# A change to a kernel

A Trainium2 kernel in Tile for eight cores. Each change is traced through the code before it is run; then its result is given, and at the end why.

## The inputs

From the reference program:

~~~python
D_MODEL = 2048
BATCH = 1
SEQ = 256
DEPTH = 1
CHUNK = 64
NORM_EPS = 1e-6
RWKV_HEAD_DIM = 64
RWKV_HEADS = D_MODEL // RWKV_HEAD_DIM
RWKV_DECAY_LORA = 96
RWKV_AAA_LORA = 96
RWKV_GATE_LORA = 256
RWKV_GN_EPS = 64e-5
GDN_HEAD_DIM = 128
GDN_HEADS = D_MODEL // GDN_HEAD_DIM
GDN_CONV = 4
D_FF = -(-8 * D_MODEL // (3 * 256)) * 256
RWKV_SPLITS = (D_MODEL, D_MODEL, D_MODEL, RWKV_DECAY_LORA, RWKV_AAA_LORA, RWKV_GATE_LORA)
RWKV_COLS = sum(RWKV_SPLITS)
IN_SPLITS = (RWKV_COLS, 3 * D_MODEL, D_MODEL, GDN_HEADS, GDN_HEADS, D_MODEL, D_MODEL)
IN_COLS = sum(IN_SPLITS)
kernel_name = 'hybrid_rwkv7_gdn_sandwich_block'
_drawn_inputs = setup_float32
def setup_float32(seed: int = 0) -> dict:
    key = jax.random.key(0)
    ks = jax.random.split(key, 26)
    L, D = DEPTH, D_MODEL
    nrm = lambda kk, shape, s: s * jax.random.normal(kk, shape, jnp.float32)
    gain = lambda kk, shape: 1.0 + nrm(kk, shape, 0.05)
    dt = jnp.exp(jax.random.uniform(ks[21], (L, GDN_HEADS), jnp.float32, math.log(1e-3), math.log(1e-1)))
    return {
        'x': nrm(ks[0], (BATCH, SEQ, D), 1.0),
        'norm_mix_pre': gain(ks[1], (L, D)),
        'norm_mix_post': gain(ks[2], (L, D)),
        'norm_ffn_pre': gain(ks[3], (L, D)),
        'norm_ffn_post': gain(ks[4], (L, D)),
        'w_in': nrm(ks[5], (L, D, IN_COLS), D ** -0.5),
        'rwkv_mix': jax.random.uniform(ks[6], (L, RWKV_COLS), jnp.float32),
        'rwkv_w0': jnp.linspace(-5.0, 1.0, D, dtype=jnp.float32)[None, :] + nrm(ks[7], (L, D), 0.1),
        'rwkv_w2': nrm(ks[8], (L, RWKV_DECAY_LORA, D), 0.1 * RWKV_DECAY_LORA ** -0.5),
        'rwkv_a0': nrm(ks[9], (L, D), 0.1),
        'rwkv_a2': nrm(ks[10], (L, RWKV_AAA_LORA, D), 0.1 * RWKV_AAA_LORA ** -0.5),
        'rwkv_g2': nrm(ks[11], (L, RWKV_GATE_LORA, D), RWKV_GATE_LORA ** -0.5),
        'rwkv_k_k': 0.85 + nrm(ks[12], (L, D), 0.05),
        'rwkv_k_a': gain(ks[13], (L, D)),
        'rwkv_r_k': nrm(ks[14], (L, RWKV_HEADS, RWKV_HEAD_DIM), 0.1),
        'rwkv_ln_w': gain(ks[15], (L, D)),
        'rwkv_ln_b': nrm(ks[16], (L, D), 0.02),
        'gdn_conv_w': nrm(ks[17], (L, GDN_CONV, 3 * D), GDN_CONV ** -0.5),
        'gdn_a_log': jnp.log(jax.random.uniform(ks[18], (L, GDN_HEADS), jnp.float32, 1.0, 16.0)),
        'gdn_dt_bias': dt + jnp.log(-jnp.expm1(-dt)),
        'gdn_norm_w': gain(ks[19], (L, GDN_HEAD_DIM)),
        'w_out': nrm(ks[20], (L, D, D), D ** -0.5),
        'ffn_w_gate': nrm(ks[22], (L, D, D_FF), D ** -0.5),
        'ffn_w_up': nrm(ks[23], (L, D, D_FF), D ** -0.5),
        'ffn_w_down': nrm(ks[24], (L, D_FF, D), D_FF ** -0.5),
    }
def setup_float32(seed=0):
    import zlib
    import numpy as np
    out = dict(_drawn_inputs(seed))
    spreads = {}
    factors = {'rwkv_w2': 8.0, 'rwkv_k_k': 4.411, 'rwkv_ln_b': 5.102}
    for name, (base, spread) in spreads.items():
        noise = np.random.default_rng([zlib.crc32(name.encode()), seed]).standard_normal(out[name].shape)
        drawn = base * np.exp(spread * noise) if base else spread * noise
        out[name] = jnp.asarray(drawn.astype(out[name].dtype))
    for name, factor in factors.items():
        out[name] = (out[name] * factor).astype(out[name].dtype)
    return out
def setup_inputs():
    return {k: jnp.asarray(v).astype(jnp.bfloat16) for k, v in setup_float32(0).items()}
~~~

## The kernel

This version passes the check below. Parts that the changes do not touch are left out, as marked.

~~~python
import numpy as np
import ml_dtypes
import concourse.bass as bass
from concourse import mybir
from concourse.kernels.custom_comms import mesh
BF = mybir.dt.bfloat16
F32 = mybir.dt.float32
U16 = mybir.dt.uint16
A = mybir.ActivationFunctionType
M = mybir.AluOpType
AXL = mybir.AxisListType
G8 = [list(range(8))]
AX = ("core_a", "core_b", "hbm")
D = 2048
KC = 16
# ... lines 16 to 25 left out
def _tables():
# ... lines 27 to 30 left out
    t["le"] = (p <= f)
    t["lt"] = (p < f)
    t["gt"] = (p > f)
# ... lines 34 to 36 left out
    t["l1"] = t["u1"].T
# ... lines 38 to 45 left out
def kernel(tc, ins, outs):
    nc = tc.nc
    V, S, P, T = nc.vector, nc.scalar, nc.gpsimd, nc.tensor
    SP = nc.sync
    pid_s = nc.sync.partition_id()
    pid_p = nc.gpsimd.partition_id()
    w_in = ins["w_in"][0].rearrange("(k p) c -> p k c", p=128)
    from contextlib import ExitStack
    with ExitStack() as es:
        cp = es.enter_context(tc.sbuf_pool(name="const", bufs=1))
# ... lines 56 to 68 stand in the diff
            return pm.tile([128, 512], F32, name="sm", tag="sm")
        es_rec = ExitStack()
        cur = [es_rec.enter_context(tc.sbuf_pool(name="rec", bufs=1))]
        def sb(shape, dt, name, tag=None, bufs=None):
            return cur[0].tile(shape, dt, name=name, tag=tag or name, bufs=bufs)
        def fl(ap):
            n = len(ap.shape)
            if n == 3:
                return ap.rearrange("p a b -> p (a b)")
            if n == 4:
                return ap.rearrange("p a b c -> p (a b c)")
            return ap
        def run(*gens):
            gens = list(gens)
            while gens:
                for g in list(gens):
                    try:
                        next(g)
                    except StopIteration:
                        gens.remove(g)
        st_ = {}
        BG = []
        def pump(n=1):
            for _ in range(n):
                for g in list(BG):
                    if next(g, StopIteration) is StopIteration:
                        BG.remove(g)
        def chain(*gens):
            for g in gens:
                yield from g
# ... lines 99 to 101 left out
        mk = cp.tile([128, len(names), 128], BF, name="mk")
# ... lines 103 to 107 left out
        epst = cp.tile([128, 2], F32, name="epst")
# ... lines 109 to 114 left out
        MK = {n: mk[:, i, :] for i, n in enumerate(names)}
        identf, trif = mf[:, 0, :], mf[:, 1, :]
        wlo = wp.tile([128, KC, 60], BF, name="wlo")
        xn = sb([128, KC, 256], BF, "xn")
# ... lines 119 to 123 left out
        Nn = sb([128, 12, 128], BF, "Nn")
        T0 = sb([128, 12, 128], BF, "Ti")
        Y0 = sb([128, 12, 128], BF, "Yi")
# ... lines 127 to 132 left out
        def wtile(name):
            wtile.n += 1
            return wp.tile([128, KC, 256], BF, name=name, tag="w%d" % ((wtile.n - 1) % 7))
        wtile.n = 0
        def wload(name, c0, w=None):
            if w is None:
# ... lines 139 to 141 left out
        def rsq(src, n, scale, eps, name, dt=F32):
            t = sb([128, n], F32, name + "_t")
            V.tensor_scalar(t[:], src, scale, eps, M.mult, M.add)
# ... lines 145 to 147 left out
        def rsqA(src, n, scale, eps, name):
            t = sb([128, n], F32, name + "_t")
            S.activation(t[:], src, A.Sqrt, scale=scale, bias=eps)
# ... lines 151 to 155 left out
        cc_lo = es_lo.enter_context(tc.collective(replica_groups=G8, shared_outs=[lall[:]], sems=1))
        with tc.manual_schedule():
# ... lines 158 to 163 left out
            actw = cp.tile([128, 1], F32, name="actw")
            S.activation(actw[:], vecA[:, 0:1], A.Tanh)
            S.dma_start(out=fl(mk[:]), in_=tab[:, :])
# ... lines 167 to 170 left out
            S.dma_start(out=fl(mf[:]), in_=tabf[:, :])
# ... lines 172 to 177 left out
            P.memset(epst[:, 0:1], 64e-5)
            P.memset(epst[:, 1:2], 4e-6)
            P.dma_start(out=agb[:, 0, :], in_=ins["gdn_a_log"][0:1, :].to_broadcast([128, 2]))
            P.dma_start(out=agb[:, 1, :], in_=ins["gdn_dt_bias"][0:1, :].to_broadcast([128, 2]))
# ... lines 182 to 189 left out
            V.tensor_tensor_reduce(fl(xn[:, 8:16, :]), x_tm[:, 0, :], x_tm[:, 0, :], 1.0, 0.0, M.mult, M.add, xss[:, 0:1])
            S.activation(fl(xn[:, 0:8, :]), x_tm[:, 1, :], A.Square, accum_out=xss[:, 1:2])
# ... lines 192 to 198 left out
            r1 = [rsq(xss[:, 0:1], 1, 1.0 / D, 1e-6, "r10")]
            V.tensor_copy(vecA[:], trp[:, 0:16])
            r1.append(rsq(xss[:, 1:2], 1, 1.0 / D, 1e-6, "r11"))
            for hf in range(2):
                for tt in range(2):
# ... lines 204 to 210 stand in the diff
                    T.transpose(tps[q][:, kk * 256 + tt * 128:kk * 256 + (tt + 1) * 128], x_tm[:, tt, k * 128:(k + 1) * 128], ident)
            for k in range(16):
                src = tps[k // 4][:, (k % 4) * 256:(k % 4 + 1) * 256]
                if k // 4 in (1, 3):
                    S.activation(xn[:, k, :], src, A.Identity, scale=vecA[:, k:k + 1])
                else:
                    V.tensor_scalar(xn[:, k, :], src, vecA[:, k:k + 1], None, M.mult)
# ... lines 218 to 221 left out
            for tt in range(2):
                for k in range(KC):
                    T.matmul(lops[:, tt * 60:(tt + 1) * 60], xn[:, k, tt * 128:(tt + 1) * 128], wlo[:, k, :], start=k == 0, stop=k == KC - 1)
# ... lines 225 to 236 left out
            for t_ in (T0, Y0):
                P.tensor_copy(t_[:], ident.unsqueeze(1).to_broadcast([128, 12, 128]))
            P.memset(Nn[:], 0.0)
            MM = sb([128, 2, 4, 2, 2, 128], BF, "MM", tag="xm")
            MKT = MM[:, 0]
            MBT = MM[:, 1]
            P.memset(MM[:], 0.0)
            for g in range(2):
                P.tensor_copy(RZ[g][:].rearrange("p l q t -> p (l q) t"), ident.unsqueeze(1).to_broadcast([128, 20, 128]))
            P.dma_start(out=w13[:, 0, :], in_=ins["norm_mix_post"][0:1, :].to_broadcast([128, 256]))
            P.dma_start(out=w13[:, 1, :], in_=ins["norm_ffn_post"][0:1, :].to_broadcast([128, 256]))
            P.dma_start(out=w13[:, 2, :], in_=ins["norm_ffn_pre"][0:1, bass.ds(pid_p * 256, 256)].to_broadcast([128, 256]))
# ... lines 249 to 251 left out
        def proj_g(res, w, c0=0, m0=128, m1=128, c1=128, step=8):
            pp = proj_ps()
            res.append(pp)
            n = 0
            for m, (c, w_) in enumerate(((c0, m0), (c1, m1))):
                for k in range(KC):
                    T.matmul(pp[0:w_, m * 256:(m + 1) * 256], w[:, k, c:c + w_], xn[:, k, :], start=k == 0, stop=k == KC - 1)
                    n += 1
                    if n % step == 0:
                        yield
        def proj(w, c0=0, m0=128, m1=128, c1=128):
            res = []
            for _ in proj_g(res, w, c0, m0, m1, c1):
                pump()
            return res[0]
        def shiftmix(out, src, np_, mc, oc):
            S.activation(out[0:np_, :], src[0:np_, :], A.Identity, scale=oc[0:np_])
            V.scalar_tensor_tensor(out[0:np_, 1:256], src[0:np_, 0:255], mc[0:np_], out[0:np_, 1:256], M.mult, M.add)
        def shiftmix2(dst, src, i0, di):
            for j in range(2):
                S.activation(dst[:, j, :], src[:, j * 256:(j + 1) * 256], A.Identity, scale=omm[:, i0 + di * j:i0 + di * j + 1])
            for j in range(2):
                V.scalar_tensor_tensor(dst[:, j, 1:256], src[:, j * 256:j * 256 + 255], vec[:, i0 + di * j:i0 + di * j + 1], dst[:, j, 1:256], M.mult, M.add)
        def col(i, src=None):
            return (src or vec)[:, i:i + 1]
# ... lines 277 to 282 left out
        cc = es_cc.enter_context(tc.collective(replica_groups=G8, shared_outs=[t[:] for l in (mall, ssa, hwall, ss2a) for t in l], sems=8))
        sems_a = list(cc.sems)
        def ag(dst, src, cc=cc, sems=sems_a):
            s_ = sems.pop(0)
            cc.remote_dma_broadcast_einops(dst, src, remote_sem=s_, repeat="R p f -> S p R f")
            cc.wait_inc(s_, 16, acquire=[dst])
# ... lines 289 to 296 left out
        wz = wload("wz", 6592 + 6144)
        wga = wload("wga", 14816)
        wgb = wload("wgb", 14816 + 2048)
        be = sb([128, 2, 2], F32, "be")
        S.activation(be[:], ba[:, :, 0:2], A.Tanh, scale=0.5)
        V.tensor_scalar(be[:], be[:], 0.5, 0.5, M.mult, M.add)
# ... lines 303 to 307 left out
        V.tensor_tensor(zz[:], ba[:, :, 2:4], agb[:, 1:2, :].to_broadcast([128, 2, 2]), M.add)
# ... lines 309 to 315 left out
        S.activation(ez[:], ez[:], A.Ln, bias=1.0)
        V.scalar_tensor_tensor(zz[:], zz[:], 0.0, ez[:], M.max, M.add)
        gg = sb([128, 2, 2], F32, "gg")
        V.scalar_tensor_tensor(gg[:], zz[:], -1.0, ea[:].unsqueeze(1).to_broadcast([128, 2, 2]), M.mult, M.mult)
# ... lines 320 to 326 left out
        def gproj(g, w):
            res = []
# ... lines 329 to 332 left out
        def conv(g, nm):
# ... lines 334 to 337 left out
            t_ = sb([128, 512], BF, "tsil", bufs=2)
# ... lines 339 to 396 left out
        S.activation(th[:], th[:], A.Identity, bias=1.0)
        cum = sb([128, 4, 128], F32, "cum")
        V.tensor_tensor_scan(fl(cum[:]), fl(rst[:]), th[:], 0.0, M.mult, M.add)
        cumc = sb([128, 4, 129], F32, "cumc", tag="f2b")
        V.tensor_tensor(cumc[:, :, 1:129], cum[:], cum[:, :, 63:64].to_broadcast([128, 4, 128]), M.subtract)
        V.tensor_scalar(cumc[:, :, 0:1], cum[:, :, 63:64], -1.0, None, M.mult)
        ep = sb([128, 4, 129], BF, "ep")
        S.activation(ep[:], cumc[:], A.Exp, scale=CDEC)
        em = sb([128, 4, 128], BF, "em")
        S.activation(em[:], cumc[:, :, 1:129], A.Exp, scale=-CDEC)
# ... lines 407 to 409 left out
        V.tensor_tensor(scl[:].unsqueeze(2), cv4[:, :, 0, 128:129], cu4[:, :, 1, 63:64], M.add)
        S.activation(scl[:], scl[:], A.Exp, scale=CDEC)
        run(gproj(2, wgv))
# ... lines 413 to 422 left out
        def gdn_scores():
            smq = sm_ps()
            for i, t_ in enumerate((q2, k2)):
                sq_ = sb([128, 2, 256], BF, "sqg", tag="sqg", bufs=2)
                V.tensor_tensor(sq_[:], t_[:], t_[:], M.mult)
# ... lines 428 to 433 left out
            yield
# ... lines 435 to 438 left out
            GB = sc_ps()
            T.matmul(GB[:].rearrange("p (q t) -> p q t", q=4), ident, MK["neg"].unsqueeze(1).to_broadcast([128, 4, 128]), start=True, stop=False, skip_group_check=True)
            for c in range(2):
                for h in range(2):
                    q = c * 2 + h
                    T.matmul(GB[:, q * 128:(q + 1) * 128], gg[:, c, h:h + 1].to_broadcast([128, 128]), trif, start=False, stop=q == 3, skip_group_check=True)
            ngc = sb([128, 4], F32, "ngc")
            V.tensor_scalar(ngc[:], gc[:], -1.0, None, M.mult)
            dTi = st_["dTi"] = sb([128, 4, 128], BF, "dTi")
            for q in range(4):
                S.activation(dTi[:, q, :], GB[:, q * 128:(q + 1) * 128], A.Exp, bias=ngc[:, q:q + 1])
            for h in range(2):
                S.activation(kds[:, h:h + 1], GB[:, h * 128 + 127:h * 128 + 128], A.Exp, bias=ngc[:, h:h + 1])
            S.activation(egc[:], gc[:], A.Exp)
            V.scalar_tensor_tensor(nbeg[:], egc[:, 2:4], -1.0, be[:, 1, :], M.mult, M.mult)
            yield
            for i, (src, dst) in ((1, (k2, kh)), (0, (q2, qh))):
                bp = sc_ps()
                for h in range(2):
                    for tt in range(2):
                        o = h * 2 + tt
                        T.matmul(bp[:, o * 128:(o + 1) * 128], (rgk if i else rgq)[:, o:o + 1].to_broadcast([128, 128]), ident, start=True, stop=True)
                V.tensor_tensor(fl(dst[:]), fl(src[:]), bp[:], M.mult)
                yield
            bbp = sc_ps()
            for h in range(2):
                for c in range(2):
                    T.matmul(bbp[:, (h * 2 + c) * 128:(h * 2 + c + 1) * 128], beb[:, c, h:h + 1].to_broadcast([128, 128]), ident, start=True, stop=True)
            kb = sb([128, 2, 256], BF, "kb", tag="kk_")
            V.tensor_tensor(fl(kb[:]), fl(kh[:]), bbp[:], M.mult)
            yield
            pat = sc_ps()
            for c in range(2):
                for h in range(2):
                    q = c * 2 + h
                    cs = slice(c * 128, (c + 1) * 128)
                    T.matmul(pat[:, q * 128:(q + 1) * 128], kh[:, h, cs], kb[:, h, cs], start=True, stop=True)
            NT = sb([128, 4, 128], BF, "NT")
            V.scalar_tensor_tensor(fl(NT[:]), pat[:], -1.0, fl(dTi[:]), M.mult, M.mult)
            yield
# ... lines 479 to 482 left out
            V.copy_predicated(Nn[:, 8:12, :], MK["gt"].unsqueeze(1).to_broadcast([128, 4, 128]).bitcast(U16), tn4)
            V.copy_predicated(Y0[:, 8:12, :], MK["u1"].unsqueeze(1).to_broadcast([128, 4, 128]).bitcast(U16), NT[:])
            V.copy_predicated(T0[:, 8:12, :], MK["l1"].unsqueeze(1).to_broadcast([128, 4, 128]).bitcast(U16), Nn[:, 8:12, :])
            yield
        def gdn_tok():
            pqk = sc_ps()
            for c in range(2):
                for h in range(2):
                    q = c * 2 + h
                    cs = slice(c * 128, (c + 1) * 128)
                    T.matmul(pqk[:, q * 128:(q + 1) * 128], kh[:, h, cs], qh[:, h, cs], start=True, stop=True)
            dTi = st_["dTi"]
            V.tensor_tensor(fl(QK[:]), pqk[:], fl(dTi[:]), M.mult)
            yield
# ... lines 497 to 502 left out
                T.transpose(tgv[:, (4 + h) * 128:(5 + h) * 128], kh[:, h, 0:128], ident)
            for q in range(4):
                S.activation(Xb[:, q, :], tgv[:, q * 128:(q + 1) * 128], A.Identity, scale=beh[:, q // 2, q % 2:q % 2 + 1])
            for h in range(2):
# ... lines 507 to 512 stand in the diff
                def half(ap, w):
                    return ap.rearrange("p (n w b) -> p n w b", w=2, b=b)[:, :, w, :]
                def half4(ap, w):
                    return ap.rearrange("p q (n w b) -> p q n w b", w=2, b=b)[:, :, :, w, :]
# ... lines 517 to 531 stand in the diff
                if g == 0:
                    S.activation(half4(Tc, 0), ps4(p2), A.Identity)
                else:
                    V.tensor_copy(half4(Tc, 0), ps4(p2))
# ... lines 536 to 548 stand in the diff
            yield
        run(gdn_scores())
        BG += [levels(2), gdn_tok()]
        pk = proj(wk)
        k_ = sb([128, 2, 256], BF, "k_")
# ... lines 554 to 558 left out
        for j in range(2):
            V.tensor_scalar(kk_[:, j, :], k_[:, j, :], col(KK + j, nvec), None, M.mult)
        sqk = sb([128, 2, 256], BF, "sqk", tag="sqg", bufs=2)
        for j in range(2):
            S.activation(sqk[:, j, :], k_[:, j, :], A.Square, scale=col(KK + j))
# ... lines 564 to 570 left out
        V.tensor_copy(rne[:], rn[:].unsqueeze(2).to_broadcast([128, 8, 64]))
        trc = tr_ps()
        T.transpose(trc[:, 0:21], rowsC[:], idt[0:21, 0:21])
        vecC = cp.tile([128, 21], F32, name="vecC")
        S.activation(vecC[:], trc[:, 0:21], A.Identity)
        LNW, LNB, GNW = 0, 2, 20
        wff = vecC[:, 4:20]
        rnb = sc_ps()
        for tt in range(2):
            for j in range(2):
                o = (tt * 2 + j) * 2
                T.matmul(rnb[:, (j * 2 + tt) * 128:(j * 2 + tt + 1) * 128], fl(rne[:, o:o + 2, :]), ident,
                         start=True, stop=True)
        kkh = sb([128, 4, 128], BF, "kkh")
        V.tensor_tensor(fl(kkh[:]), fl(kk_[:]), rnb[:], M.mult)
        RA = sb([128, 2, 2, 2, 128], BF, "RA")
        r4 = r_[:].rearrange("p j (c t) -> p (j c) t", c=2)
        RAv = RA[:].rearrange("p j c w t -> p (j c) w t")
        V.tensor_tensor(RAv[:, :, 1, :], kkh[:], ep[:, :, 0:128], M.mult)
        Bt_ = sb([128, 2, 2, 128], BF, "Bt_")
        Bv = Bt_[:].rearrange("p j c t -> p (j c) t")
# ... lines 592 to 595 left out
        for j in range(2):
            S.activation(kf[:, j, :], an[:, j, :], A.Identity, scale=col(KA + j, nvec), bias=col(KA + j, omm))
        V.tensor_tensor(kf[:], kf[:], k_[:], M.mult)
        Kt_ = sb([128, 2, 2, 128], BF, "Kt_")
        V.tensor_tensor(Kt_[:].rearrange("p j c t -> p (j c) t"), kf[:].rearrange("p j (c t) -> p (j c) t", c=2), em[:], M.mult)
# ... lines 601 to 641 stand in the diff
            pv = res[0]
            v_ = sb([128, 2, 256], BF, "v_")
            shiftmix2(v_, pv[:], MIX + 2, 3)
            tv = tr_ps()
            for c in range(2):
                for j in range(2):
                    T.transpose(tv[:, (c * 2 + j) * 128:(c * 2 + j + 1) * 128], v_[:, j, c * 128:(c + 1) * 128], ident)
            Vt = st_["Vt"] = sb([128, 2, 256], BF, "Vt")
            S.activation(fl(Vt[:]), tv[:, 0:512], A.Identity)
            yield
            tk = tr_ps()
            for i, t_ in enumerate((Kt_, Bt_)):
                for j in range(2):
                    T.transpose(tk[:, (i * 2 + j) * 128:(i * 2 + j + 1) * 128], t_[:, j, 0, :], ident)
# ... lines 656 to 696 stand in the diff
                for h2 in range(2):
                    h = j * 2 + h2
                    T.matmul(xp[:, h * 64:(h + 1) * 64], MKT[:, h, c, 1, :], Vt[:, c, h * 64:(h + 1) * 64], start=c == 0, stop=True, skip_group_check=True)
            Xs = sb([128, 256], BF, "Xs", bufs=2)
# ... lines 701 to 708 stand in the diff
                for h2 in range(2):
                    h = j * 2 + h2
                    hs = slice(h * 64, (h + 1) * 64)
                    T.matmul(yp[:, hs], MKT[:, h, c, 0, :], Vt[:, c, hs], start=c == 0 and h == 0, stop=False, skip_group_check=True)
            for h in range(4):
                T.matmul(up[:, h * 64:(h + 1) * 64], Y0[:, c * 4 + h, :], Xs[:, h * 64:(h + 1) * 64], start=True, stop=True)
            U_ = sb([128, 256], BF, "U_", bufs=2)
            S.activation(U_[:], up[:, 0:256], A.Identity)
            yield
            for h in range(4):
                hs = slice(h * 64, (h + 1) * 64)
                T.matmul(yp[:, hs], MBT[:, h, c, 0, :], U_[:, hs], start=False, stop=True, skip_group_check=True)
            bs = sb([128, 4, 6], F32, "bs", bufs=2)
            st = sb([128, 4, 2], F32, "st", bufs=2)
            for h in range(4):
                V.bn_stats(bs[:, h, :], yp[:, h * 64:(h + 1) * 64])
            for h in range(4):
                V.bn_aggr(st[:, h, :], bs[:, h, :])
            rs = rsqA(st[:, :, 1], 4, 1.0, epst[:, 0:1], "gn%d" % c)
# ... lines 728 to 734 stand in the diff
                    T.matmul(sps[:, js], KBt[:, 1, js], U_[:, js], start=False, stop=True)
                for j in range(2):
                    V.scalar_tensor_tensor(S0p[:, j, :], sps[:, j * 128:(j + 1) * 128], scl[:, j:j + 1], MK["blk"], M.mult, M.mult)
            yield
            yn = sb([128, 4, 64], BF, "yn", bufs=2)
            V.tensor_tensor(yn[:], yc[:], rs[:].unsqueeze(2).to_broadcast([128, 4, 64]), M.mult)
            ty = tr_ps()
            for j in range(2):
                T.transpose(ty[:, j * 128:(j + 1) * 128], fl(yn[:])[:, j * 128:(j + 1) * 128], ident)
            cs = slice(c * 128, (c + 1) * 128)
            if c == 0:
                warm = sm_ps()
                for _ in range(9):
                    T.matmul(warm[:, 0:256], ident, fl(yn[:]), start=True, stop=True)
            V.tensor_tensor(ya[:, :, cs], ty[:, 0:256].rearrange("p (j t) -> p j t", j=2), og[:, :, cs], M.mult)
            V.tensor_tensor(mx[:, c], ya[:, :, cs], yb[:, :, cs], M.add)
            yield
        Sg = sb([128, 2, 128], BF, "Sg")
        mx = kp.tile([128, 2, 2, 128], BF, name="mx")
        hgn = cp.tile([128, 1], F32, name="hgn")
        V.tensor_scalar(hgn[:], vecC[:, GNW:GNW + 1], 0.5, None, M.mult)
        yb = sb([128, 2, 256], BF, "yb")
        def gd_out(c):
# ... lines 758 to 764 stand in the diff
                    T.matmul(wps[:, 256 + h * 128:256 + (h + 1) * 128], qh[:, h, 128:256], Sg[:, h, :], start=True, stop=True)
                X1 = sb([128, 2, 128], BF, "X1")
                for h in range(2):
                    V.scalar_tensor_tensor(X1[:, h, :], wps[:, h * 128:(h + 1) * 128], nbeg[:, h:h + 1], Xb[:, 2 + h, :], M.mult, M.add)
                o1b = sb([128, 2, 128], F32, "o1b")
                for h in range(2):
# ... lines 771 to 788 stand in the diff
            if c == 0:
                V.tensor_copy(fl(O[:]), op[:, 0:256])
            else:
                V.tensor_tensor(fl(O[:]), op[:, 0:256], fl(o1b[:]), M.add)
            oss = sb([128, 2], F32, "oss", bufs=2)
# ... lines 794 to 796 left out
            yield
            ro = rsq(oss[:], 2, 1.0 / 128, 1e-6, "ro%d" % c)
            On = sb([128, 2, 128], BF, "On", bufs=2)
            for h in range(2):
                V.tensor_scalar(On[:, h, :], O[:, h, :], ro[:, h:h + 1], None, M.mult)
            to = tr_ps()
            for h in range(2):
                T.transpose(to[:, h * 128:(h + 1) * 128], On[:, h, :], ident)
# ... lines 805 to 812 stand in the diff
        wg = []
        for i in range(6):
            n = 128 if i < 5 else 64
            gt_ = wp.tile([128, KC, 256], BF, name="wgu%d" % i, tag="w%d" % ((i + 3) % 7))
            SP.dma_start(out=gt_[:, :, 0:n], in_=ins["ffn_w_gate"][0].rearrange("(k p) c -> p k c", p=128)[:, :, i * 128:i * 128 + n])
# ... lines 818 to 829 stand in the diff
        def wout(c):
            yop = proj_ps()
            for k in range(KC):
                T.matmul(yop[:, 0:256], mall[c][:, k // 2, (k % 2) * 128:(k % 2 + 1) * 128], wo[:, k, :], start=k == 0, stop=k == KC - 1)
            ssl = kp.tile([128, 1], F32, name="ssl%d" % c)
            S.activation(jk2[:], yop[:, 0:256], A.Square, accum_out=ssl[:])
            ag(ssa[c][:], ssl[:])
            if c == 0:
                V.tensor_tensor(ywb[:], yop[:, 0:256], w13[:, 0, :], M.mult)
                ag(hwall[0][:], ywb[:])
# ... lines 840 to 850 stand in the diff
        E_ = mybir.EngineType
        with tc.manual_schedule(engines={E_.PE, E_.DVE, E_.Activation, E_.Pool}):
            send_mx(0)
            wout(0)
            run(g1)
            send_mx(1)
        es_rec.close()
        cur[0] = es.enter_context(tc.sbuf_pool(name="post", bufs=1, reuse_waits="tile"))
# ... lines 859 to 864 left out
        hx0 = sb([128, KC, 128], BF, "hx0")
# ... lines 866 to 870 left out
        def total(src, nm, eps):
            t_ = sb([128, 1], F32, nm)
            V.tensor_reduce(t_[:], src[:].rearrange("p r t -> p t r"), AXL.X, M.add)
            if eps is None:
                return rsqA(t_[:], 1, 1.0 / D, epst[:, 1:2], nm + "r")
            return rsq(t_[:], 1, 1.0 / D, eps, nm + "r")
        def bcast(r):
            bp = sm_ps()
            T.matmul(bp[:, 0:128], r[:, 0:1].to_broadcast([128, 128]), identf, start=True, stop=True)
            return bp
        ra = [None, None]
        def h_mm(b):
            hp = sc_ps()
            for kk in range(4):
                k = b * 4 + kk
                T.matmul(hp[:, kk * 128:(kk + 1) * 128], xt0[:, k * 128:(k + 1) * 128], ident, start=True, stop=False)
                T.matmul(hp[:, kk * 128:(kk + 1) * 128], hwall[0][:, k // 2, (k % 2) * 128:(k % 2 + 1) * 128], dra[:], start=False, stop=True)
            V.tensor_tensor(hx0[:, b * 4:b * 4 + 4, :], hp[:].rearrange("p (k t) -> p k t", k=4),
                            wff[:, b * 4:b * 4 + 4].unsqueeze(2).to_broadcast([128, 4, 128]), M.mult)
        def resid(c):
            V.scalar_tensor_tensor(htm[:, c, :], htm[:, c, :], ra[c][:, 0:1], xo[:, c, :], M.mult, M.add)
# ... lines 892 to 894 left out
        def hsend1():
# ... lines 896 to 899 left out
            V.tensor_copy(fl(hw1[:]), th_[:, 0:256])
            ag(hwall[1][:], fl(hw1[:]))
# ... lines 902 to 905 left out
        def ffn_mm(c, i0, i1, fp=None, o=0):
            fp = fp or proj_ps()
            for ii, i in enumerate(range(i0, i1), o):
                for m in range(2 if i < 5 else 1):
                    for k in range(KC):
                        T.matmul(fp[:, (ii * 2 + m) * 128:(ii * 2 + m + 1) * 128], wg[i][:, k, m * 128:(m + 1) * 128],
                                 hx0[:, k, :] if c == 0 else hwall[1][:, k // 2, (k % 2) * 128:(k % 2 + 1) * 128],
                                 start=k == 0, stop=k == KC - 1)
            return fp
        def ffn_h0():
            fp = proj_ps()
# ... lines 917 to 920 left out
            for b in range(4):
# ... lines 922 to 925 left out
                for k in range(b * 4, b * 4 + 4):
                    for ii in range(2):
                        for m in range(2):
                            T.matmul(fp[:, (ii * 2 + m) * 128:(ii * 2 + m + 1) * 128], wg[ii][:, k, m * 128:(m + 1) * 128], hx0[:, k, :],
                                     start=k == 0 and ii == 0 and m == 0, stop=k == KC - 1, skip_group_check=True)
            return fp
        def ffn_act(c, i0, i1, fp):
            gu = sb([128, 2, 2, 128], BF, "gu", bufs=2)
            gth = sb([128, 2, 128], BF, "gth", bufs=2)
            nf = min(i1, 5) - i0
            V.tensor_tensor(gu[:, 0:nf], fp[:, 0:nf * 256].rearrange("p (i m t) -> p i m t", m=2, t=128),
                            rbb[c][:].unsqueeze(1).unsqueeze(1).to_broadcast([128, nf, 2, 128]), M.mult)
# ... lines 938 to 941 left out
            def act(pp_, a, b):
                S.activation(gth[0:pp_, a:b], gu[0:pp_, a:b, 0, :], A.Tanh, scale=0.5)
                V.scalar_tensor_tensor(gth[0:pp_, a:b], gth[0:pp_, a:b], 1.0, gu[0:pp_, a:b, 0, :], M.add, M.mult)
# ... lines 945 to 948 left out
        def down_mm(c):
            dp = sc_ps()
            seq = [(r, i) for i in range(5) for r in range(8)] + [(r, 5) for r in range(8)]
            for n_, (r, i) in enumerate(seq):
                np_ = 128 if i < 5 else 64
                hh, wd_, ii = (hpc[c], wdA, i) if i < 4 else (hpd[c], wdB, i - 4)
                T.matmul(dp[:, 0:256], hh[0:np_, r, ii, :], wd_[0:np_, r, ii, :], start=n_ == 0, stop=n_ == len(seq) - 1)
# ... lines 956 to 960 left out
        def fin(c, dp):
# ... lines 962 to 965 left out
            V.tensor_tensor(oo[:], ot[:], htm[:, c, :], M.add)
            ag(oall[c][:], oo[:], cc2, sems_b)
            SP.dma_start(out=outs[0][0, c * 128:(c + 1) * 128, :].rearrange("p (r c) -> p r c", r=8), in_=oall[c][:])
        def hsend(c, part):
            if part == 0:
                ag(hpc[c][:].rearrange("p r i t -> p r (i t)"), fl(hid[c][:, 0:4, :]), cc2, sems_b)
# ... lines 972 to 983 stand in the diff
            ffn_mm(0, 2, 3, fp2)
            norm2(0)
            hsend1()
            P.memset(wdA[0:1, :, 0, 0:1], 0.0)
# ... lines 988 to 1018 left out
~~~

## The check

Each version is built for the chip and then run in the instruction-level simulator with its race detector on. The run must end, and the outputs must be finite and agree with the reference within bounds. A version can fail by a data race, a semaphore race, a deadlock, NaN or inf, wrong values, a read of memory that it has not written, or a refusal by the build. The simulator fills memory that was never written with NaN and refuses most reads of bytes that still belong to an earlier tile. Tile gives a tile its slot at its first write; tiles of one tag take their slots in the order in which the code first writes them, while other ready work may be reordered; a deadlock over slots is found when the kernel is built.

## Change 1, to the kernel above

~~~diff
--- before.py
+++ after.py
@@ -56,13 +56,17 @@
         wp = es.enter_context(tc.sbuf_pool(name="wts", bufs=1))
         kp = es.enter_context(tc.sbuf_pool(name="keep", bufs=1))
         pj = es.enter_context(tc.psum_pool(name="pj", bufs=2))
-        ps = es.enter_context(tc.psum_pool(name="ps", bufs=4))
+        ps = es.enter_context(tc.psum_pool(name="ps", bufs=2))
         pt = es.enter_context(tc.psum_pool(name="pt", bufs=1))
         pm = es.enter_context(tc.psum_pool(name="pm", bufs=1))
         def proj_ps():
             return pj.tile([128, 512], F32, name="proj", tag="proj")
-        def sc_ps():
-            return ps.tile([128, 512], F32, name="sc", tag="sc")
+        def sc_ps(t=None):
+            if t is None:
+                t = "AB"[sc_ps.n % 2]
+                sc_ps.n += 1
+            return ps.tile([128, 512], F32, name="sc" + t, tag="sc" + t)
+        sc_ps.n = 0
         def tr_ps():
             return pt.tile([128, 1024], BF, name="tr", tag="tr")
         def sm_ps():
@@ -204,7 +208,7 @@
                     hs = slice(hf * 1024, (hf + 1) * 1024)
                     V.tensor_scalar(x_tm[:, tt, hs], x_tm[:, tt, hs], r1[tt][:, 0:1], None, M.mult)
             tps = [tr_ps(), pj.tile([128, 1024], BF, name="xtp", tag="proj"), pj.tile([128, 1024], BF, name="xtp", tag="proj"),
-                   ps.tile([128, 1024], BF, name="xtp", tag="sc")]
+                   ps.tile([128, 1024], BF, name="xtp", tag="scA")]
             for q, tt in ((0, 0), (1, 0), (0, 1), (1, 1), (2, 0), (3, 0), (2, 1), (3, 1)):
                 for kk in range(4):
                     k = q * 4 + kk
@@ -507,6 +511,7 @@
                 S.activation(Kd[:, h, :], tgv[:, (4 + h) * 128:(5 + h) * 128], A.Identity, scale=kds[:, h:h + 1])
             yield
         def levels(g):
+            tg = "A" if g == 0 else "B"
             gs = slice(g * 4, g * 4 + 4)
             Tc, Yc = T0[:, gs, :], Y0[:, gs, :]
             for li, b in enumerate((2, 4, 8, 16, 32)):
@@ -517,15 +522,15 @@
                 def ps4(t):
                     return t[:, 0:256].rearrange("p (q n b) -> p q n b", q=4, b=b)
                 R = RZ[g % 2][:, li]
-                p1 = sc_ps()
+                p1 = sc_ps(tg)
                 for q in range(4):
                     T.matmul(p1[:, q * 64:(q + 1) * 64], Nn[:, g * 4 + q, :], half(Yc[:, q, :], 1), start=True, stop=True)
                 V.copy_predicated(half4(R, 1), half(MK["u%d" % b], 1).unsqueeze(1).to_broadcast([128, 4, 64 // b, b]).bitcast(U16), ps4(p1))
                 yield
-                p3 = sc_ps()
+                p3 = sc_ps(tg)
                 for q in range(4):
                     T.matmul(p3[:, q * 64:(q + 1) * 64], Tc[:, q, :], half(R[:, q, :], 1), start=True, stop=True)
-                p2 = sc_ps()
+                p2 = sc_ps(tg)
                 for q in range(4):
                     T.matmul(p2[:, q * 64:(q + 1) * 64], R[:, q, :], half(Tc[:, q, :], 0), start=True, stop=True)
                 S.activation(half4(Yc, 1), ps4(p3), A.Identity)
@@ -536,13 +541,13 @@
                 if g == 2:
                     P.tensor_copy(R, ident.unsqueeze(1).to_broadcast([128, 4, 128]))
                 yield
-            p1 = sc_ps()
+            p1 = sc_ps(tg)
             for q in range(4):
                 T.matmul(p1[0:64, q * 64:(q + 1) * 64], Nn[64:128, g * 4 + q, 0:64], Yc[64:128, q, 64:128], start=True, stop=True)
             R6 = sb([64, 4, 64], BF, "R6%d" % g)
             S.activation(fl(R6[:]), p1[0:64, 0:256], A.Identity)
             yield
-            p3 = sc_ps()
+            p3 = sc_ps(tg)
             for q in range(4):
                 T.matmul(p3[0:64, q * 64:(q + 1) * 64], Tc[0:64, q, 0:64], R6[:, q, :], start=True, stop=True)
             V.tensor_copy(Yc[0:64, :, 64:128], p3[0:64, 0:256].rearrange("p (q t) -> p q t", q=4))
@@ -601,41 +606,37 @@
         q1 = sb([128, 2, 256], BF, "q1")
         V.tensor_tensor(q1[:], r_[:], kf[:], M.mult)
         pump(2)
-        def scores():
-            def mask_bc(i, shape):
-                return mk[:, i, :].unsqueeze(1).to_broadcast(shape).bitcast(U16)
-            iLE, iGT, iL1, iU1 = names.index("le"), names.index("gt"), names.index("l1"), names.index("u1")
-            N8 = Nn[:, 0:8, :].rearrange("p (c j h) t -> p h c j t", c=2, j=2)
-            T8 = T0[:, 0:8, :].rearrange("p (c j h) t -> p h c j t", c=2, j=2)
-            Y8 = Y0[:, 0:8, :].rearrange("p (c j h) t -> p h j c t", c=2, j=2)
-            for h2 in range(2):
-                hp = slice(h2 * 64, h2 * 64 + 64)
-                pn = sc_ps()
-                for c in range(2):
-                    for j in range(2):
-                        q = c * 2 + j
-                        T.matmul(pn[:, q * 128:(q + 1) * 128], RA[hp, j, c, 1, :], Bt_[hp, j, c, :], start=True, stop=True)
+        def mask_bc(i, n):
+            return mk[:, i, :].unsqueeze(1).to_broadcast([128, n, 128]).bitcast(U16)
+        iLE, iGT, iL1, iU1 = (names.index(n_) for n_ in ("le", "gt", "l1", "u1"))
+        def scores(c, tg):
+            pn = sc_ps(tg)
+            for h in range(4):
+                hp = slice(h % 2 * 64, h % 2 * 64 + 64)
+                T.matmul(pn[:, h * 128:(h + 1) * 128], RA[hp, h // 2, c, 1, :], Bt_[hp, h // 2, c, :], start=True, stop=True)
+            yield
+            pn4 = pn[:].rearrange("p (h t) -> p h t", h=4)
+            V.copy_predicated(Nn[:, c * 4:c * 4 + 4, :], mask_bc(iGT, 4), pn4)
+            V.copy_predicated(T0[:, c * 4:c * 4 + 4, :], mask_bc(iL1, 4), pn4)
+            for j in range(2):
+                pb = sc_ps(tg)
+                for h2 in range(2):
+                    hp = slice(h2 * 64, h2 * 64 + 64)
+                    T.matmul(pb[:, h2 * 256:(h2 + 1) * 256], Bt_[hp, j, c, :], RA[hp, j, c, :, :].rearrange("p w t -> p (w t)"), start=True, stop=True)
                 yield
-                pn4 = pn[:].rearrange("p (c j t) -> p c j t", c=2, j=2)
-                for c in range(2):
-                    V.copy_predicated(N8[:, h2, c], mask_bc(iGT, [128, 2, 128]), pn4[:, c])
-                    V.copy_predicated(T8[:, h2, c], mask_bc(iL1, [128, 2, 128]), pn4[:, c])
-                for j in range(2):
-                    h = j * 2 + h2
-                    pb = sc_ps()
-                    for c in range(2):
-                        T.matmul(pb[:, c * 256:(c + 1) * 256], Bt_[hp, j, c, :], RA[hp, j, c, :, :].rearrange("p w t -> p (w t)"), start=True, stop=True)
-                    yield
-                    pb4 = pb[:].rearrange("p (c w t) -> p c w t", c=2, w=2)
-                    V.copy_predicated(MBT[:, h, :, 0, :], mask_bc(iLE, [128, 2, 128]), pb4[:, :, 0, :])
-                    V.copy_predicated(Y8[:, h2, j], mask_bc(iU1, [128, 2, 128]), pb4[:, :, 1, :])
-                    pkk = sc_ps()
-                    for c in range(2):
-                        T.matmul(pkk[:, c * 256:(c + 1) * 256], Kt_[hp, j, c, :], RA[hp, j, c, :, :].rearrange("p w t -> p (w t)"), start=True, stop=True)
-                    yield
-                    pk4 = pkk[:].rearrange("p (c x) -> p c x", c=2)
-                    for c in range(2):
-                        V.copy_predicated(MKT[:, h, c, :, :].rearrange("p w t -> p (w t)"), mk[:, iLE:iLE + 2, :].rearrange("p w t -> p (w t)").bitcast(U16), pk4[:, c])
+                pb4 = pb[:].rearrange("p (h w t) -> p h w t", h=2, w=2)
+                V.copy_predicated(Y0[:, c * 4 + j * 2:c * 4 + j * 2 + 2, :], mask_bc(iU1, 2), pb4[:, :, 1, :])
+                V.copy_predicated(MBT[:, j * 2:j * 2 + 2, c, 0, :], mask_bc(iLE, 2), pb4[:, :, 0, :])
+        def scores_k(c, tg):
+            for j in range(2):
+                pkk = sc_ps(tg)
+                for h2 in range(2):
+                    hp = slice(h2 * 64, h2 * 64 + 64)
+                    T.matmul(pkk[:, h2 * 256:(h2 + 1) * 256], Kt_[hp, j, c, :], RA[hp, j, c, :, :].rearrange("p w t -> p (w t)"), start=True, stop=True)
+                yield
+                for h2 in range(2):
+                    V.copy_predicated(MKT[:, j * 2 + h2, c, :, :].rearrange("p w t -> p (w t)"), mk[:, iLE:iLE + 2, :].rearrange("p w t -> p (w t)").bitcast(U16),
+                                      pkk[:, h2 * 256:(h2 + 1) * 256])
         def vside():
             res = []
             yield from proj_g(res, wv)
@@ -656,41 +657,38 @@
             KBt = st_["KBt"] = sb([128, 2, 256], BF, "KBt")
             S.activation(fl(KBt[:]), tk[:, 0:512], A.Identity)
             yield
-            bo = sc_ps()
+            bo = sc_ps("B")
             for j in range(2):
                 T.matmul(bo[:, j * 256:(j + 1) * 256], blkrk[:, j, :], q1[:, j, :], start=True, stop=True)
             bv = st_["bv"] = sb([128, 512], BF, "bv")
             V.tensor_tensor(bv[:], bo[:], fl(v_[:]), M.mult)
             for j in range(2):
                 S.activation(bv[:, j * 256:(j + 1) * 256], bv[:, j * 256:(j + 1) * 256], A.Identity, bias=col(LNB + j, vecC))
-            ogp = sc_ps()
+            ogp = sc_ps("B")
             for j in range(2):
                 for k in range(2):
                     T.matmul(ogp[:, j * 256:(j + 1) * 256], g2[:, k, j * 128:(j + 1) * 128], sg[:, k, :], start=k == 0, stop=k == 1)
             og = st_["og"] = sb([128, 2, 256], BF, "og")
             S.activation(fl(og[:]), ogp[:], A.Identity)
-        run(chain(vside()), scores(), *BG)
-        BG.clear()
-        Vt, KBt, bv, og = (st_[n] for n in ("Vt", "KBt", "bv", "og"))
-        def gate_z():
-            res = []
-            yield from proj_g(res, wz)
-            t_ = sb([128, 512], BF, "tz", tag="tsil", bufs=2)
-            S.activation(t_[:], res[0][:], A.Tanh, scale=0.5)
-            z2 = st_["z2"] = sb([128, 2, 256], BF, "z2")
-            V.scalar_tensor_tensor(fl(z2[:]), t_[:], 1.0, res[0][:], M.add, M.mult)
-        def gate(w, nm, dst):
-            res = []
-            yield from proj_g(res, w)
-            t_ = sb([128, 512], BF, "tg" + nm, tag="tsil", bufs=2)
-            S.activation(t_[:], res[0][:], A.Tanh, scale=0.5)
-            V.scalar_tensor_tensor(fl(dst[:]), t_[:], 1.0, fl(dst[:]), M.add, M.mult)
-            if nm == "a":
-                S.activation(actw[:], t_[:, 0:1], A.Sqrt, scale=0.0, bias=epst[:, 1:2])
         ya = sb([128, 2, 256], BF, "ya")
         S0p = sb([128, 2, 128], BF, "S0p")
+        z2 = sb([128, 2, 256], BF, "z2")
+        def proj_h(w, c):
+            pp = proj_ps()
+            for m in range(2):
+                for k in range(KC):
+                    T.matmul(pp[:, m * 128:(m + 1) * 128], w[:, k, m * 128:(m + 1) * 128], xn[:, k, c * 128:(c + 1) * 128], start=k == 0, stop=k == KC - 1)
+            return pp
+        def gate(w, nm, dst, c):
+            pp = proj_h(w, c)
+            t_ = sb([128, 2, 128], BF, "tg" + nm, tag="tsil", bufs=2)
+            S.activation(fl(t_[:]), pp[:, 0:256], A.Tanh, scale=0.5)
+            cs = slice(c * 128, (c + 1) * 128)
+            src = pp[:, 0:256].rearrange("p (j t) -> p j t", j=2) if nm == "z" else dst[:, :, cs]
+            V.scalar_tensor_tensor(dst[:, :, cs], t_[:], 1.0, src, M.add, M.mult)
+            return t_
         def rw_x(c):
-            xp = sc_ps()
+            xp = sc_ps("AB"[c])
             for j in range(2):
                 if c == 1:
                     T.matmul(xp[:, j * 128:(j + 1) * 128], RA[:, j, 1, 1, :], S0p[:, j, :], start=True, stop=False, skip_group_check=True)
@@ -701,8 +699,9 @@
             S.activation(Xs[:], xp[:, 0:256], A.Identity)
             return Xs
         def rw_out(c, Xs):
-            up = sc_ps()
-            yp = sc_ps()
+            tg = "AB"[c]
+            up = sc_ps(tg)
+            yp = sc_ps(tg)
             for j in range(2):
                 if c == 1:
                     T.matmul(yp[:, j * 128:(j + 1) * 128], RA[:, j, 1, 0, :], S0p[:, j, :], start=j == 0, stop=False, skip_group_check=True)
@@ -728,7 +727,7 @@
             yc = sb([128, 4, 64], F32, "yc")
             V.tensor_tensor(yc[:], yp[:, 0:256].rearrange("p (h t) -> p h t", h=4), st[:, :, 0:1].to_broadcast([128, 4, 64]), M.subtract)
             if c == 0:
-                sps = sc_ps()
+                sps = sc_ps(tg)
                 for j in range(2):
                     js = slice(j * 128, (j + 1) * 128)
                     T.matmul(sps[:, js], KBt[:, 0, js], Vt[:, 0, js], start=True, stop=False)
@@ -758,7 +757,7 @@
             if c == 0:
                 Xc = Xb[:, 0:2, :]
             else:
-                wps = sc_ps()
+                wps = sc_ps("B")
                 for h in range(2):
                     T.matmul(wps[:, h * 128:(h + 1) * 128], kh[:, h, 128:256], Sg[:, h, :], start=True, stop=True)
                 for h in range(2):
@@ -771,18 +770,18 @@
                     S.activation(o1b[:, h, :], wps[:, 256 + h * 128:256 + (h + 1) * 128], A.Identity, scale=egc[:, 2 + h:3 + h])
                 Xc = X1[:]
                 yield
-            up = sc_ps()
+            up = sc_ps("B")
             for h in range(2):
                 T.matmul(up[:, h * 128:(h + 1) * 128], Y0[:, 8 + c * 2 + h, :], Xc[:, h, :], start=True, stop=True)
             Ug = sb([128, 2, 128], BF, "Ug", bufs=2)
             V.tensor_copy(fl(Ug[:]), up[:, 0:256])
             yield
             if c == 0:
-                sgp = sc_ps()
+                sgp = sc_ps("B")
                 for h in range(2):
                     T.matmul(sgp[:, h * 128:(h + 1) * 128], Kd[:, h, :], Ug[:, h, :], start=True, stop=True)
                 S.activation(fl(Sg[:]), sgp[:, 0:256], A.Identity)
-            op = sc_ps()
+            op = sc_ps("B")
             for h in range(2):
                 T.matmul(op[:, h * 128:(h + 1) * 128], QK[:, c * 2 + h, :], Ug[:, h, :], start=True, stop=True)
             O = sb([128, 2, 128], F32, "O", bufs=2)
@@ -805,8 +804,6 @@
             cs = slice(c * 128, (c + 1) * 128)
             S.activation(yb[:, :, cs], to[:, 0:256].rearrange("p (h t) -> p h t", h=2), A.Identity, scale=hgn[:])
             yield
-        Xs0 = rw_x(0)
-        run(levels(0), levels(1), chain(gd_out(0), gd_out(1)))
         wo = wp.tile([128, KC, 256], BF, name="wo", tag="w2")
         SP.dma_start(out=wo[:], in_=ins["w_out"][0].rearrange("(k p) c -> p k c", p=128))
         SP.dma_start(out=xt0[:], in_=ins["x"][0, 0:128, :])
@@ -818,12 +815,14 @@
             SP.dma_start(out=gt_[:, :, n:2 * n], in_=ins["ffn_w_up"][0].rearrange("(k p) c -> p k c", p=128)[:, :, i * 128:i * 128 + n])
             wg.append(gt_)
         fd = ins["ffn_w_down"][0].rearrange("(r q) c -> r q c", r=8)
-        def fold():
-            V.tensor_tensor(bv[:], bv[:], fl(og[:]), M.mult)
-            for j in range(2):
-                V.tensor_scalar(og[:, j, :], og[:, j, :], col(LNW + j, vecC), None, M.mult)
-            V.tensor_tensor(yb[:], yb[:], st_["z2"][:], M.mult)
-            V.tensor_tensor(fl(yb[:]), fl(yb[:]), bv[:], M.add)
+        def fold(c):
+            cs = slice(c * 128, (c + 1) * 128)
+            bvc = bv[:].rearrange("p (j t) -> p j t", j=2)[:, :, cs]
+            V.tensor_tensor(bvc, bvc, og[:, :, cs], M.mult)
+            for j in range(2):
+                V.tensor_scalar(og[:, j, cs], og[:, j, cs], col(LNW + j, vecC), None, M.mult)
+            V.tensor_tensor(yb[:, :, cs], yb[:, :, cs], z2[:, :, cs], M.mult)
+            V.tensor_tensor(yb[:, :, cs], yb[:, :, cs], bvc, M.add)
         ywb = kp.tile([128, 256], BF, name="ywb")
         htm = kp.tile([128, 2, 256], F32, name="htm")
         jk2 = kp.tile([128, 256], BF, name="jk2")
@@ -840,11 +839,26 @@
             V.tensor_tensor(htm[:, c, :], yop[:, 0:256], w13[:, 0, :], M.mult)
         def send_mx(c):
             ag(mall[c][:], fl(mx[:, c]))
-        run(gate_z())
-        run(gate(wgb, "b", st_["z2"]))
-        run(gate(wga, "a", og))
-        fold()
+        run(scores(0, "A"), *BG)
+        BG.clear()
+        run(levels(0))
+        run(vside(), scores_k(0, "B"))
+        Vt, KBt, bv, og = (st_[n] for n in ("Vt", "KBt", "bv", "og"))
+        Xs0 = rw_x(0)
+        gate(wz, "z", z2, 0)
+        run(gd_out(0))
+        gate(wga, "a", og, 0)
+        gate(wgb, "b", z2, 0)
+        fold(0)
         run(rw_out(0, Xs0))
+        run(scores(1, "B"))
+        run(levels(1), scores_k(1, "B"))
+        gate(wz, "z", z2, 1)
+        run(gd_out(1))
+        gate(wga, "a", og, 1)
+        tl_ = gate(wgb, "b", z2, 1)
+        S.activation(actw[:], tl_[:, 0, 0:1], A.Sqrt, scale=0.0, bias=epst[:, 1:2])
+        fold(1)
         g1 = rw_out(1, rw_x(1))
         next(g1)
         next(g1)
@@ -972,12 +986,12 @@
             else:
                 ag(hpd[c][:].rearrange("p r i t -> p r (i t)"), fl(hid[c][:, 4:6, :]), cc2, sems_b)
         with tc.manual_schedule(engines={E_.PE, E_.DVE, E_.Activation, E_.Pool}):
-            wout(1)
             ra[0] = total(ssa[0], "ra0", None)
             V.tensor_scalar(dra[:], ident, ra[0][:, 0:1], None, M.mult)
             for c in range(2):
                 V.memset(hid[c][64:128, 5, :], 0.0)
             fp1 = ffn_h0()
+            wout(1)
             ra[1] = total(ssa[1], "ra1", 4e-6)
             resid(1)
             fp2 = proj_ps()
~~~

### Trace

1. The diff, hunk by hunk.
 - Hunk 1: pool `ps` goes from one tag of four slots to tags `scA` and `scB` of two slots. `sc_ps(t)` takes a tag or alternates.
 - Hunk 2: one startup tile moves to tag `scA`.
 - Hunks 3–5: `levels(g)` uses tag A for g=0 and B otherwise.
 - Hunk 6: `scores` is split by chunk c instead of by head half h2. `pn`, `pb` and `pkk` now mix both halves, and `scores_k` is new.
 - Hunk 7: `bo` and `ogp` use B, `z2` is allocated early, and gates are done per chunk through `proj_h`.
 - Hunks 8–12: `rw_x`, `rw_out` and `gd_out` get fixed tags, and the old run lines go.
 - Hunks 13–14: `fold(c)` and a new sequence of runs.
 - Hunk 15: `wout(1)` moves after `ffn_h0()`.

2. PSUM space. pj 2 + scA 2 + scB 2 + pt 1 + pm 1 = 8 banks of 2 KiB, which is all there are. `xtp` at [128, 1024] BF is 2048 bytes, one bank. It fits.

3. `levels` with two slots. Trip b=2: `p1` is written, then read by `V.copy_predicated(half4(R, 1), ...)`. `p3` takes the other slot, and `p2` can take `p1`'s because its reader precedes it. The next `p1` takes a slot whose reader (`S.activation(half4(Yc, 1), ps4(p3), ...)`) is already written. At b=32 and in the tail, the 64-partition `p1` and `p3` are read before their slot is requested again. No tile is held over a yield.

4. Could `run(levels(1), scores_k(1, "B"))` run out of B slots? `pkk` for j=0 is held over a yield while `levels` asks for `p3` and then `p2`. With `pkk` and `p3` live, `p2` must wait. The readers of `p3` (ACT, writing the second half of Yc) and of `pkk` (DVE, writing MKT) do not depend on `p2`, which reads R and the first half of Tc. This region lies outside the manual schedules, so those ready readers may go ahead. No cycle. `run(vside(), scores_k(0, "B"))` has the same shape, with `bo` and `ogp` coming after projection yields.

5. `rw_out(0)` in tag A: `xp`, `yp`, `up`, `sps`. `up` can take `xp`'s slot after the `Xs` activation. `sps` follows the `U_` activation that reads `up`, and also `V.tensor_tensor(yc[:], yp...)`. Whichever slot it gets, the readers come earlier. `gd_out(1)`: `wps` is read by X1 and `o1b` before `up`, and `up` is read before `op`. Closed.

6. Indices in `scores(0, "A")`. For h=0..3, `RA[hp, h // 2, c, 1, :]` puts head j*2+h2 at columns h*128, and `Nn[:, c * 4:c * 4 + 4, :]` receives four heads in that order. The old view `"p (c j h) t"` had the same order. `pb4[:, :, 1, :]` goes to Y0 slots c*4+j*2+h2, and w=0 goes to `MBT[:, j * 2:j * 2 + 2, c, 0, :]`, shape [128, 2, 128], matching `mask_bc(iLE, 2)`. The values agree with the old layout.

7. Which array rows do these matmuls use? `hp = slice(h % 2 * 64, h % 2 * 64 + 64)`. In `pn`, h=0 contracts partitions 0–63, h=1 partitions 64–127, h=2 again 0–63, h=3 again 64–127. All four write `pn[:, h * 128:(h + 1) * 128]`: partitions 0–127 of one 2 KiB bank, at byte offsets 0, 512, 1024 and 1536. These are two row tiles of 64 rows alternating in one bank.

8. Is anything placed between h=0 and h=1? There is no yield and no other tile; the matmuls are adjacent on the TensorE queue. The PSUM page of the Trainium skill says that different row tiles cannot access one PSUM bank at the same time, that software must synchronise them, and that such writes of four or more fp32 columns raise a PSUM collision. Here each writes 128 columns. Queue order might seem to close this, since the skill's TensorE page says matmuls start and complete in program order. However, that page also has matmuls in distinct row groups running concurrently, starting about 4 ns apart, so ordered starts do not keep the writes apart. Between two TensorE instructions Tile gives queue order only, which does not suffice across row tiles; the skill's Tile page says to give each row tile its own PSUM tile.

9. Did the removed code have this? It looped `for h2 in range(2)` outermost, and `pn`, `pb` and `pkk` were each requested inside one h2. Every matmul into a given tile used the same `hp`. The hunk removes that separation. The mixing recurs in `pb` (`h2 * 256`, both halves) and `pkk`, for both chunks. Other printed partial-row matmuls keep apart: the `levels` tail uses rows 64–127 for `p1` and rows 0–63 for `p3`, separate tiles, and `down_mm` mixes a 128-row tile with a 64-row tile that overlaps it in rows 0–63. The finding stands.

10. Identity bases. `RZ[0]` is used by g=2 and restored by `P.tensor_copy(R, ident...)` before g=0 writes it, ordered through tile dependencies. g=1 uses `RZ[1]`, set at startup. `MM` is cleared by `P.memset(MM[:], 0.0)` before the predicated copies. No unwritten read.

11. Names. `Vt, KBt, bv, og` are bound after `run(vside(), ...)`, before `rw_x(0)` and `fold(0)`. `z2` columns cs are written by `gate(wz, "z", z2, 0)` before `gate(wgb, "b", z2, 0)` reads them, and the c=1 half likewise. In `gate`, the "z" case has one PSUM input, `src`, and SBUF `t_`, which is legal. `rw_x(1)` reads S0p, written in `rw_out(0)`, and MKT of c=1, written in `scores_k(1, "B")`.

12. Weight slots. `wo` and the `wgu` DMAs are now written before `vside` reads `wv`. A slot is released only after all accessors of its old tile, and nothing in `vside` visibly needs those new weights. The gates already came after these DMAs. `wtile`'s full order is not printed.

13. `wout(1)` after `ffn_h0()`, in a manual schedule, with pj at two slots: `fp1`, `yop`, then `fp2`. `yop`'s readers (the Square activation and the `htm` multiply) come before `fp2`, so its slot can be freed without waiting on `fp1`. If slots were instead taken in strict rotation, `fp2` would wait for `fp1`'s reader; allocation is from the free slots. The printed `ag` calls keep their order, and each pops its own semaphore by `sems.pop(0)`.

14. Weighing. Slots, layouts, names and semaphores close on the printed lines. The row-tile mixing of steps 7–9 does not, and it is met first at `pn` in `scores(0, "A")`: two TensorE writes from different row groups into one bank, ordered only by the queue. The remaining doubt is whether the simulator's detector watches this pair. The forecast is a PSUM bank conflict reported as a data race.

Verdict before the run: it fails with a data race (chance of passing: 27 in 100).

### Result

The version failed with a data race.

~~~text
concourse.bass_interp.WorkerRaceCondition: Worker process crashed during simulation: 1 (exit code 1), 2 (exit code 1), 3 (exit code 1), 4 (exit code 1), 5 (exit code 1), 6 (exit code 1), 7 (exit code 1), 8 (exit code 1)
Worker 1 raised bass_rust.PsumBankConflict: PSUM bank conflict (core 0): PE WRITE(scA_1000) and the earlier PE WRITE(scA_1000) both use PSUM bank 3, partitions 0-31, and nothing orders them: the earlier instruction is PE instruction #942 and engine PE is only synchronized with PE instructions through #870. PSUM collision: two Tensor Engine matmuls from different row tiles (stationary operands at SBUF partitions 0 and 64, tiling mode 64x128) write the same PSUM bank quadrant (partitions 0-127 and 0-127) without ordering. The PE array runs different row tiles of one tiling mode concurrently; on  [cut]
Prior Instruction I-1001 :  PE Matmult wait:S[DVE_88]>=115 out=[dt.float32@scA_1000_set:[[512, 128], [1, 128]]] in=[dt.bfloat16@Bt__937_set:[[512, 64], [1, 128]], dt.bfloat16@RA_935_set+128:[[1024, 64], [1, 128]]] start_tensor_calc=True stop_tensor_calc=True tile_size=(64, 128) tile_position=(0, 0) ldweights=False  layer=timed_kernel
Current Instruction I-1002 :  PE Matmult out=[dt.float32@scA_1000_set+128:[[512, 128], [1, 128]]] in=[dt.bfloat16@Bt__937_set+32768:[[512, 64], [1, 128]], dt.bfloat16@RA_935_set+65664:[[1024, 64], [1, 128]]] start_tensor_calc=True stop_tensor_calc=True tile_size=(64, 128) tile_position=(64, 0) ldweights=False  layer=timed_kernel
Prior Instruction Traceback:
File "kernel.py", line 842, in kernel
run(scores(0, "A"), *BG)
File "kernel.py", line 90, in run
next(g)
File "kernel.py", line 616, in scores
T.matmul(pn[:, h * 128:(h + 1) * 128], RA[hp, h // 2, c, 1, :], Bt_[hp, h // 2, c, :], start=True, stop=True)
~~~

## Trying a fix

Steps 7 to 9 found this: I-1001 at tile_position (0, 0) and I-1002 at (64, 0) are h=0 and h=1 of `pn`, both in scA_1000. `pb` and `pkk` repeat the mix. Grouping every tile by h2 gives each row tile its own bank.

~~~diff
--- before.py
+++ after.py
@@ -611,31 +611,35 @@
         iLE, iGT, iL1, iU1 = (names.index(n_) for n_ in ("le", "gt", "l1", "u1"))
         def scores(c, tg):
-            pn = sc_ps(tg)
-            for h in range(4):
-                hp = slice(h % 2 * 64, h % 2 * 64 + 64)
-                T.matmul(pn[:, h * 128:(h + 1) * 128], RA[hp, h // 2, c, 1, :], Bt_[hp, h // 2, c, :], start=True, stop=True)
-            yield
-            pn4 = pn[:].rearrange("p (h t) -> p h t", h=4)
-            V.copy_predicated(Nn[:, c * 4:c * 4 + 4, :], mask_bc(iGT, 4), pn4)
-            V.copy_predicated(T0[:, c * 4:c * 4 + 4, :], mask_bc(iL1, 4), pn4)
-            for j in range(2):
+            gs = slice(c * 4, c * 4 + 4)
+            N2 = Nn[:, gs, :].rearrange("p (j h) t -> p h j t", j=2)
+            T2 = T0[:, gs, :].rearrange("p (j h) t -> p h j t", j=2)
+            Y2 = Y0[:, gs, :].rearrange("p (j h) t -> p h j t", j=2)
+            B2 = MBT[:, :, c, 0, :].rearrange("p (j h) t -> p h j t", j=2)
+            for h2 in range(2):
+                hp = slice(h2 * 64, h2 * 64 + 64)
+                pn = sc_ps(tg)
+                for j in range(2):
+                    T.matmul(pn[:, j * 128:(j + 1) * 128], RA[hp, j, c, 1, :], Bt_[hp, j, c, :], start=True, stop=True)
+                yield
+                pn4 = pn[:, 0:256].rearrange("p (j t) -> p j t", j=2)
+                V.copy_predicated(N2[:, h2], mask_bc(iGT, 2), pn4)
+                V.copy_predicated(T2[:, h2], mask_bc(iL1, 2), pn4)
                 pb = sc_ps(tg)
-                for h2 in range(2):
-                    hp = slice(h2 * 64, h2 * 64 + 64)
-                    T.matmul(pb[:, h2 * 256:(h2 + 1) * 256], Bt_[hp, j, c, :], RA[hp, j, c, :, :].rearrange("p w t -> p (w t)"), start=True, stop=True)
+                for j in range(2):
+                    T.matmul(pb[:, j * 256:(j + 1) * 256], Bt_[hp, j, c, :], RA[hp, j, c, :, :].rearrange("p w t -> p (w t)"), start=True, stop=True)
                 yield
-                pb4 = pb[:].rearrange("p (h w t) -> p h w t", h=2, w=2)
-                V.copy_predicated(Y0[:, c * 4 + j * 2:c * 4 + j * 2 + 2, :], mask_bc(iU1, 2), pb4[:, :, 1, :])
-                V.copy_predicated(MBT[:, j * 2:j * 2 + 2, c, 0, :], mask_bc(iLE, 2), pb4[:, :, 0, :])
+                pb4 = pb[:].rearrange("p (j w t) -> p j w t", j=2, w=2)
+                V.copy_predicated(Y2[:, h2], mask_bc(iU1, 2), pb4[:, :, 1, :])
+                V.copy_predicated(B2[:, h2], mask_bc(iLE, 2), pb4[:, :, 0, :])
         def scores_k(c, tg):
-            for j in range(2):
+            for h2 in range(2):
+                hp = slice(h2 * 64, h2 * 64 + 64)
                 pkk = sc_ps(tg)
-                for h2 in range(2):
-                    hp = slice(h2 * 64, h2 * 64 + 64)
-                    T.matmul(pkk[:, h2 * 256:(h2 + 1) * 256], Kt_[hp, j, c, :], RA[hp, j, c, :, :].rearrange("p w t -> p (w t)"), start=True, stop=True)
+                for j in range(2):
+                    T.matmul(pkk[:, j * 256:(j + 1) * 256], Kt_[hp, j, c, :], RA[hp, j, c, :, :].rearrange("p w t -> p (w t)"), start=True, stop=True)
                 yield
-                for h2 in range(2):
+                for j in range(2):
                     V.copy_predicated(MKT[:, j * 2 + h2, c, :, :].rearrange("p w t -> p (w t)"), mk[:, iLE:iLE + 2, :].rearrange("p w t -> p (w t)").bitcast(U16),
-                                      pkk[:, h2 * 256:(h2 + 1) * 256])
+                                      pkk[:, j * 256:(j + 1) * 256])
         def vside():
             res = []
~~~

Every `pn`, `pb` and `pkk` now receives one `hp` only, and a bank changes row tile only after its reader. Chunks and tags stay. Each `scores` call requests four tiles instead of three, one held at a time, so two slots should do. The strided views must match the head order j*2+h2. The first run stopped before the later chunk runs and the moved `wout(1)`, so a hidden fault there is the main risk. Chance of passing: 73 in 100.

The patched version passed the check.

The run confirms the repair; the patched version was not run on a chip. It cures the fault: `pn`, `pb` and `pkk` now each take one `hp`, with no wait added to the same tiles. Chunks and tags stay. It gives up the four-head `pn`: two half-filled tiles replace it, and its two predicated copies become four. The three regroupings ran together, so the run does not prove those of `pb` and `pkk` needed.

## Why change 1 failed

Different row tiles may not write one PSUM bank at the same time, and software must keep them apart: the message states this rule, and the Trainium skill's PSUM page agrees. The old code had `h2` outermost and requested each tile inside it. A bank could pass to the other row tile only after its readers had finished.

A run on the chip would be harmed too: the page measured error 1004 at four or more fp32 columns, and here each matmul into `pn` writes 128.

The trace in hindsight. The forecast was right. Steps 7 and 8 decided it and hold: adjacent matmuls on rows 0–63 and 64–127 into one bank, with queue order not enough between row tiles. Step 9 correctly found the separation that the hunk removed, and the same mixing in `pb` and `pkk`, which the patched version no longer has.

Two slips decide nothing. `rw_x` gets its tag, and `run(chain(vside()), scores(), *BG)` goes, in hunk 7 and not in hunks 8–12 as step 1 has it; the old `run(gate_z())` and the two gate runs after it go in hunk 14. In step 3 only the tail's `p1` and `p3` have 64 partitions, while those at b=32 have 128.

The result settles step 14's doubt whether the detector watches this pair. Step 12 rested partly on `wtile`'s order, which is not fully printed, and step 13 on free-slot allocation; the patched version keeps those lines and passes, so neither fails the check.

To carry over. When a change regroups TensorE matmuls that use fewer than 128 contraction rows, list the start partition of the operands for every matmul into each PSUM tile: on trn2, two different row tiles of one tiling mode must not write one bank × quadrant with only queue order between them.
